# A change to a kernel

A Trainium2 kernel in Tile. Each change is traced through the code before it is run; then its result is given, and at the end why.

## The inputs

From the reference program:

~~~python
D_MODEL = 1024
BATCH = 1
SEQ = 256
DEPTH = 1
MIX_WIDTH = D_MODEL
FNET_WIDTH = MIX_WIDTH // 2
FNET_GROUPS = 4
FNET_GROUP_DIM = FNET_WIDTH // FNET_GROUPS
HEAD_DIM = 64
N_Q_HEADS = (MIX_WIDTH - FNET_WIDTH) // HEAD_DIM
N_KV_HEADS = 2
GQA_GROUP = N_Q_HEADS // N_KV_HEADS
ATTN_WIDTH = N_Q_HEADS * HEAD_DIM
KV_WIDTH = N_KV_HEADS * HEAD_DIM
IN_WIDTH = FNET_WIDTH + ATTN_WIDTH + 2 * KV_WIDTH
D_FF = 2752
GRID_W = 64
AXIS_DIM = HEAD_DIM // 2
ROPE_THETA = 10000.0
Q_BLOCK = 128
EPS = 1e-6
DEPTH_2 = 2
N_A = DEPTH_2 // 2
N_B = DEPTH_2 - N_A
CONV_W = 3
N_HEADS = 8
HEAD_DIM_2 = D_MODEL // N_HEADS
BLOCK = 256
TOPK = 3
Q_CHUNK = 32
ROT_DIM = HEAD_DIM_2 // 4
ROPE_THETA_2 = 500000.0
MEM_LEN = 256
MEM_HEADS = 4
MEM_HEAD_DIM = D_MODEL // MEM_HEADS
D_FF_2 = ((8 * D_MODEL + 3 * 256 - 1) // (3 * 256)) * 256
_drawn_inputs = setup_inputs
def setup_inputs(seed=0):
    out = dict(first_inputs(seed))
    for name, value in second_inputs(seed + 1).items():
        if name != "x":
            out[name + "_2"] = value
    return out
def setup_inputs(seed=0):
    import zlib
    import numpy as np
    out = dict(_drawn_inputs(seed))
    spreads = {}
    factors = {'fnet_b': 2.73,
     'q_norm': 8.0,
     'k_norm': 8.0,
     'norm_mem_2': 8.0,
     'norm_memkv_2': 8.0,
     'norm_ffn_2': 3.566,
     'norm_final_2': 2.799,
     'kv_norm_2': 8.0}
    for name, (base, spread) in spreads.items():
        noise = np.random.default_rng([zlib.crc32(name.encode()), seed]).standard_normal(out[name].shape)
        drawn = base * np.exp(spread * noise) if base else spread * noise
        out[name] = __import__('jax').numpy.asarray(drawn.astype(out[name].dtype))
    for name, factor in factors.items():
        out[name] = (out[name] * factor).astype(out[name].dtype)
    return out
~~~

## The kernel

This version passes the check below. Parts that the changes do not touch are left out, as marked.

~~~python
import fractions
import math
from contextlib import ExitStack
import numpy as np
import concourse.bass as bass
import concourse.tile as tile
from concourse import mybir
F32 = mybir.dt.float32
F32R = mybir.dt.float32r
BF16 = mybir.dt.bfloat16
I32 = mybir.dt.int32
AF = mybir.ActivationFunctionType
ALU = mybir.AluOpType
AX = mybir.AxisListType
PSUM = bass.MemoryType.PSUM
P = 128
T = 256
D = 1024
KB = D // P
EPS = 1e-6
# ... lines 21 to 27 stand in the diff
    "0x1.72ba440000000p-10", "0x1.46831a0000000p-11", "0x1.1f91f00000000p-12", "0x1.fa8b840000000p-14",
    "0x1.be21880000000p-15", "0x1.88ec220000000p-16", "0x1.5a0f4e0000000p-17", "0x1.30c94e0000000p-18",
]
INS = [
    "x", "ffn1_norm", "ffn1_w_gate", "ffn1_w_up", "ffn1_w_down", "mix_norm", "w_in", "fnet_w", "fnet_b",
    "q_norm", "k_norm", "w_out", "ffn2_norm", "ffn2_w_gate", "ffn2_w_up", "ffn2_w_down", "final_norm", "mem_2",
# ... lines 34 to 37 left out
def shape_constants():
    c = {}
    i = np.arange(128)
    a = 2.0 * np.pi * ((i[:, None] * i[None, :]) % 128) / 128.0
    c["dft_c"] = np.concatenate([np.cos(a), np.sin(a)], 1).astype(np.float32)
    i = np.arange(256)
    a = 2.0 * np.pi * ((i[:, None] * i[None, :]) % 256) / 256.0
    s = 1.0 / math.sqrt(256 * 128)
    c["dft_s"] = np.concatenate([np.cos(a) * s, -np.sin(a) * s], 1).astype(np.float32)
    inv = np.float32(10000.0) ** (-np.arange(0, 32, 2, dtype=np.float32) / np.float32(32))
    inv = inv.astype(np.float32)
    rows = np.repeat(np.arange(4, dtype=np.float32), 64)
    cols = np.tile(np.arange(64, dtype=np.float32), 4)
    ang = np.stack([rows[:, None] * inv[None, :], cols[:, None] * inv[None, :]], 1).astype(np.float64)
    cs, sn = np.cos(ang), np.sin(ang)
    tab = np.stack([np.stack([cs, cs], 2), np.stack([sn, -sn], 2)], 1)
    c["rope1"] = tab.reshape(256, 128).astype(np.float32)
    c["invf"] = np.array([float.fromhex(v) for v in INV_FREQ_2], np.float32).reshape(1, 16)
    k = np.arange(128)
# ... lines 57 to 62 stand in the diff
def halves(pairs):
# ... lines 64 to 70 stand in the diff
        self.xp = pool("xp")
        self.hp = pool("hp")
        self.wp = pool("wp")
        self.tp = pool("tp")
        self.kp = pool("kp")
# ... lines 76 to 86 stand in the diff
        return self.fl() if self.fill else self.bank("at", AT)
# ... lines 88 to 97 stand in the diff
            tag, bufs = "fs", 4
        elif n <= 8:
# ... lines 100 to 106 stand in the diff
        else:
            self.nc.scalar.activation(o, i, AF.Copy, scale=scale)
    def tt(self, o, a, b, op):
        self.nc.vector.tensor_tensor(o, a, b, op)
    def stt(self, o, a, s, b, op0, op1):
        self.nc.vector.scalar_tensor_tensor(o, a, s, b, op0=op0, op1=op1)
    def split(self, src, shape=(P, 2, T)):
        hi, lo = self.h(shape, F32R), self.h(shape, F32R)
        self.copy(hi, src)
        self.tt(lo, src, hi.bitcast(F32), ALU.subtract)
        return hi, lo
    def mm3(self, o, wh, wl, xh, xl, start, stop):
        mm = self.nc.tensor.matmul
        mm(o, wh, xh, start=start, stop=False, skip_group_check=True)
        mm(o, wl, xh, start=False, stop=False, skip_group_check=True)
        mm(o, wh, xl, start=False, stop=stop, skip_group_check=True)
    def row2(self, rb):
        return rb[:, None, :].to_broadcast([P, 2, T])
    def turn(self, o, i):
# ... lines 126 to 138 stand in the diff
        self.nc.sync.dma_start(r[:, :full], src[k0 * P:(k0 + full) * P, c0:c0 + ncol].rearrange("(k p) c -> p k c", p=P))
        if full == nk:
            self.copy(h_, r)
            self.tt(l, r, h_.bitcast(F32), ALU.subtract)
        else:
            self.nc.sync.dma_start(raw[64:, full, :ncol], src[(k0 + full) * P:, c0:c0 + ncol])
# ... lines 145 to 148 left out
        return hi, lo
    def form_b(self, src, c0, X, ncol=256, offs=(0, 128)):
        ps = self.mm()
        nk, n, step = len(X), 0, 2 if self.fill else 4
        for k0 in range(0, nk, step):
            m = min(step, nk - k0)
            wh, wl = self.piece(src, k0, m, c0, ncol)
            for i, o in enumerate(offs):
                for k in range(m):
                    xh, xl = X[k0 + k]
                    p0 = P - xh.shape[0]
                    n += 1
                    self.mm3(ps[:, i], wh[p0:, k, o:o + P], wl[p0:, k, o:o + P], xh, xl, n == 1, n == 2 * nk)
        return ps
    def form_a(self, src, c0, X):
        ps = self.mm()
        n, step = 0, 2 if self.fill else 4
        for k0 in range(0, KB, step):
            wh, wl = self.piece(src, k0, step, c0, 256)
            for t in range(2):
                for k in range(step):
                    xh, xl = (a[:, t * P:(t + 1) * P] for a in X[k0 + k])
                    n += 1
                    self.mm3(ps[:, t], xh, xl, wh[:, k], wl[:, k], n == 1, n == 2 * KB)
# ... lines 173 to 183 stand in the diff
            g = gain[:, 2 * q + i:2 * q + i + 1]
            self.copy(hi[:, i], src[:, i], g)
            self.stt(lo[:, i], src[:, i], g, hi[:, i].bitcast(F32), ALU.mult, ALU.subtract)
        return hi, lo
    def square(self, o, src, q, gain):
        if gain is None:
            self.nc.scalar.activation(o, src, AF.Square)
        else:
            for i in range(2):
# ... lines 193 to 199 stand in the diff
        self.square(o, src, q, gain)
        if q < 3:
            self.tt(st[0], st[0], o, ALU.add)
            return st
        return st + [o]
    def meansq(self, st):
        ps = self.at()
        n = 0
        for a in st:
            for t in range(2):
                for i in range(2):
                    n += 1
                    self.nc.tensor.matmul(ps[:, 0, t:t + 1], a[:, i, t * P:(t + 1) * P], self.rdim, start=n == 1,
                                          stop=n == 4 * len(st), skip_group_check=True)
        return ps[:, 0, :2]
    def pow_m05(self, o, i, n):
        self.nc.gpsimd.tensor_tensor(o, i, self.mhalf[:, :n], ALU.pow)
# ... lines 217 to 223 stand in the diff
        ps = self.at()
# ... lines 225 to 231 stand in the diff
        nc, d, c = self.nc, self.d, self.c
        cst = self.cst
        xr = []
        for q in range(4):
# ... lines 236 to 254 stand in the diff
        X = []
        for q in range(4):
            ps = self.at() if q % 2 else self.fl()
# ... lines 258 to 264 stand in the diff
            st = self.stat(st, q, xq)
        r = self.rstd(self.meansq(st))
        self.cur = Norm(halves(X), r, self.bcast(r))
        lst = ["mix_norm", "ffn2_norm", "final_norm", "norm_mix_2", "norm_mem_2", "norm_memkv_2", "norm_ffn_2",
               "norm_final_2", "kv_norm_2", "conv_w_2", "fnet_b"]
        sz = {n: int(np.prod(d[n].shape)) // P for n in lst}
        self.gcol = {}
        groups, used = [[], []], [0, 0]
        for n in lst:
            g = 0 if used[0] + sz[n] <= P else 1
            groups[g].append((n, used[g]))
            used[g] += sz[n]
        for g in range(2):
            row = self.t((P, P))
            for n, o in groups[g]:
                src = d[n]
                if len(src.shape) > 1:
                    src = src.rearrange({2: "a b -> (a b)", 3: "a b c -> (a b c)"}[len(src.shape)])
                nc.gpsimd.dma_start(row[o:o + sz[n], :], src.rearrange("(a b) -> a b", b=P))
# ... lines 284 to 294 stand in the diff
            ps = self.form_b(src, q * T, X)
            x = self.x[q]
            if scale is None:
                self.tt(x, ps, x, ALU.add)
            else:
                tmp = self.t()
                self.tt(tmp, ps, self.row2(scale), ALU.mult)
# ... lines 302 to 304 left out
    def ffn(self, gate, up, down, F, nxt, half):
        n = self.cur
        H = []
        for c0 in range(0, F, 256):
# ... lines 309 to 312 left out
            self.tt(g, ps, self.row2(n.rb), ALU.mult)
            s = self.t()
            self.nc.scalar.activation(s, g, AF.Silu)
            ps = self.form_b(up, c0, n.X, ncol, offs)
            hv = self.t()
            self.tt(hv, ps, s, ALU.mult)
            H.append(self.split(hv))
        H = halves(H)
        if F % P:
# ... lines 322 to 328 stand in the diff
        def __init__(self, net, gains):
            self.net, self.gains = net, gains
            self.X = [[] for _ in gains]
            self.st = None
        def feed(self, q):
            net = self.net
            for i, g in enumerate(self.gains):
                self.X[i].append(net.xg(q, net.x[q], g, "h" if i else "x"))
            self.st = net.stat(self.st, q, net.x[q])
        def finish(self):
            net = self.net
            r = net.rstd(net.meansq(self.st))
            rb = net.bcast(r)
            ns = [Norm(halves(X), r, rb) for X in self.X]
            return ns[0] if len(ns) == 1 else ns
    class JointNext(Next):
        def __init__(self, net):
            super().__init__(net, [net.g_joint])
            self.st2 = None
        def feed(self, q):
            super().feed(q)
            self.st2 = self.net.stat(self.st2, q, self.net.x[q], self.net.gcol["final_norm"])
        def finish(self):
            net = self.net
            v1 = net.s([P, 2])
# ... lines 354 to 363 stand in the diff
                if not rb1:
                    rb1.append(net.bcast(r1))
                x = net.x[q]
                for i in range(2):
                    net.stt(x[:, i], x[:, i], net.gcol["final_norm"][:, 2 * q + i:2 * q + i + 1], rb1[0], ALU.mult, ALU.mult)
            return Norm(halves(self.X[0]), r, rb, [lambda q=q: post(q) for q in range(4)])
    class FinalNext:
        def __init__(self, net):
            self.net, self.st = net, None
            self.g = net.gcol["norm_final_2"]
            self.y = []
        def feed(self, q):
# ... lines 376 to 381 left out
            for i in range(2):
                for t in range(2):
                    net.turn(ps[:, t, i * P:(i + 1) * P], y[:, i, t * P:(t + 1) * P])
# ... lines 385 to 388 left out
            self.y.append(ps)
        def finish(self):
            net = self.net
            r = net.rstd(net.meansq(self.st))
            for q, y in enumerate(self.y):
# ... lines 394 to 396 left out
                eng = net.nc.scalar if q % 2 else net.nc.sync
                eng.dma_start(net.out[0, :, q * T:(q + 1) * T].rearrange("(t p) c -> p t c", p=P), o)
    def softmax_T(self, sc, scale, causal=False):
# ... lines 400 to 402 left out
        if causal:
            for t in range(2):
                nc.vector.tensor_reduce(mx[:, t:t + 1], sc[:, t, :nk[t]], AX.X, ALU.max)
        else:
            nc.vector.tensor_reduce(mx, sc, AX.X, ALU.max)
        nb = self.s([P, 2])
        if isinstance(scale, float):
            nc.vector.tensor_scalar(nb, mx, -scale, None, op0=ALU.mult)
            scs = [scale, scale]
        else:
            self.stt(nb, mx, -1.0, scale, ALU.mult, ALU.mult)
            scs = [scale[:, 0:1], scale[:, 1:2]]
        sm = self.s([P, 2])
        p = self.h()
        for t in range(2):
            nc.scalar.activation(p[:, t, :nk[t]], sc[:, t, :nk[t]], AF.Exp, bias=nb[:, t:t + 1], scale=scs[t],
                                 accum_out=sm[:, t:t + 1])
        rs = self.s([P, 2])
        nc.vector.reciprocal(rs, sm)
# ... lines 422 to 424 left out
        for kt in range(2):
            for t in range(2):
                if kt * P < nk[t]:
                    self.turn(pt[:, kt, t * P:(t + 1) * P], p[:, t, kt * P:(kt + 1) * P])
# ... lines 429 to 435 left out
    def mixer(self, nxt):
        nc, d, c, cst = self.nc, self.d, self.c, self.cst
        n = self.cur
        X = n.X
# ... lines 440 to 444 left out
        for t in range(2):
            a = self.t()
            nc.gpsimd.dma_start(a, c["dft_s"][t * P:(t + 1) * P].rearrange("p (i c) -> p i c", i=2))
            dss.append(self.split(a))
        a = self.t((P, 4, P))
        nc.gpsimd.dma_start(a, d["fnet_w"].rearrange("g c d -> c g d"))
        fw = self.split(a, (P, 4, P))
        rp = self.t((P, 2, 2, 64))
        nc.gpsimd.dma_start(rp, c["rope1"].rearrange("(t p) (a b) -> p t a b", p=P, a=2))
        tabs = []
# ... lines 455 to 461 stand in the diff
        bias = self.gcol["fnet_b"]
        M = [None] * 4
        def fnet(q, ps):
            gh, gl = self.split(ps)
            st = []
            for g in range(2):
                o = self.mm()
                hi, lo = self.h(dt=F32R), self.h(dt=F32R)
# ... lines 470 to 472 left out
                for t in range(2):
                    self.copy(hi[:, t], o[:, t], n.r[:, t:t + 1])
                    self.stt(lo[:, t], o[:, t], n.r[:, t:t + 1], hi[:, t].bitcast(F32), ALU.mult, ALU.subtract)
                st.append((hi, lo))
# ... lines 477 to 485 left out
            mh, ml = self.split(o)
            o = self.mm()
            hi, lo = self.h(dt=F32R), self.h(dt=F32R)
            for g in range(2):
                self.mm3(o[:, g], fw[0][:, 2 * q + g], fw[1][:, 2 * q + g], mh[:, g], ml[:, g], g == 0, g == 1)
            for g in range(2):
                b = bias[:, 2 * q + g:2 * q + g + 1]
                nc.scalar.activation(hi[:, g], o[:, g], AF.Identity, bias=b)
                self.stt(lo[:, g], o[:, g], b, hi[:, g].bitcast(F32), ALU.add, ALU.subtract)
            M[q] = (hi, lo)
        def heads(ps, nh):
            w = nh * 64
            raw = self.h((P, 2, w))
            for t in range(2):
                self.copy(raw[:, t], ps[:, t, :w], n.r[:, t:t + 1])
            sq = self.t((P, 2, w))
            nc.scalar.activation(sq, raw, AF.Square)
# ... lines 503 to 508 left out
            return raw, rr
        def rope(raw, nh, tab):
            v = raw.rearrange("p t (a b) -> p t a b", b=64)
            t1, t2 = self.h((P, 2, nh * 64)), self.t((P, 2, nh * 64))
            for i, o in enumerate((t1, t2)):
                self.tt(o.rearrange("p t (a b) -> p t a b", b=64), v,
                        tab[:, :, i][:, :, None, :].to_broadcast([P, 2, nh, 64]), ALU.mult)
# ... lines 516 to 523 left out
        raw, rr = heads(kv, 2)
        kn = self.t((P, 2, P))
        self.tt(kn.rearrange("p t (a b) -> p (t a) b", b=64), raw.rearrange("p t (a b) -> p (t a) b", b=64),
                rr[:, :, None].to_broadcast([P, 4, 64]), ALU.mult)
        kr = rope(kn, 2, tabs[1])
        kps = self.at()
        for e in range(2):
            dup = self.h((P, 2, 2, 64))
            nc.vector.tensor_copy(dup, kr[:, :, None, e * 64:(e + 1) * 64].to_broadcast([P, 2, 2, 64]))
            for t in range(2):
                self.turn(kps[:, e, t * P:(t + 1) * P], dup[:, t].rearrange("p a b -> p (a b)"))
        kT = self.h()
# ... lines 536 to 542 stand in the diff
            for i in range(2):
                for t in range(2):
                    self.turn(ps[:, i, t * P:(t + 1) * P], qr[:, t, i * P:(i + 1) * P])
            qT = self.h()
            self.copy(qT, ps)
            return qT, rq
        def attend(e, qT, rq):
            o = self.mm()
            for i in range(2):
                for b in range(2):
# ... lines 553 to 556 left out
                    pT = self.softmax_T(ps, rq[:, 2 * i + b, :])
# ... lines 558 to 561 left out
        qb = qheads(768)
        f0 = self.form_b(d["w_in"], 0, X)
        attend(1, *qb)
        fnet(0, f0)
        fnet(1, self.form_b(d["w_in"], 256, X))
        self.out_proj(d["w_out"], halves(M), None, nxt)
# ... lines 568 to 574 stand in the diff
        Y = []
        for q in range(4):
            c0 = q * T
            ps = self.form_b(w, D + c0, n.X)
# ... lines 579 to 585 stand in the diff
            for i in range(2):
                j = 2 * q + i
                nc.scalar.activation(g[:, i], z[:, i, 2:], AF.Copy, scale=taps[:, 16 + j:17 + j])
                self.stt(g[:, i], z[:, i, 1:T + 1], taps[:, 8 + j:9 + j], g[:, i], ALU.mult, ALU.add)
                self.stt(g[:, i], z[:, i, 0:T], taps[:, j:j + 1], g[:, i], ALU.mult, ALU.add)
# ... lines 591 to 593 left out
            Y.append(self.split(y))
            if n.post:
                n.post[q]()
        self.out_proj(d["conv_w_out_2"][0], halves(Y), n.rb, nxt)
    def mem_load(self):
        nc, d = self.nc, self.d
        self.fill = True
# ... lines 601 to 617 stand in the diff
    def mem_kv(self, l):
        self.fill = True
        w = self.d["mem_w_kv_2"][l]
        g = self.gcol["norm_memkv_2"][:, l * 8:l * 8 + 8]
        X = halves([self.xg(q, self.memT[q], g, "m") for q in range(4)])
# ... lines 623 to 634 stand in the diff
        self.fill = False
        return K, V
    def mem_attn(self, l, nxt):
        nc, d = self.nc, self.d
# ... lines 639 to 645 stand in the diff
            ps = self.at()
            k = 0
            for t in range(2):
                for i in range(2):
                    mm(ps[:, t], q[:, i, t * P:(t + 1) * P], K[h][:, i], start=i == 0, stop=i == 1, skip_group_check=True)
            pT = self.softmax_T(ps, sc)
# ... lines 652 to 655 left out
            O.append(self.split(o))
        for h in range(4):
            ps = self.form_b(d["mem_w_q_2"][l], h * T, n.X)
            q = self.h()
            self.copy(q, ps)
            attend(h, q)
# ... lines 662 to 674 stand in the diff
        parts = []
        for _ in range(6):
            e = fractions.Fraction(2) ** (math.floor(math.log2(float(two_pi))) - 11)
            q = math.floor(two_pi / e) * e
            parts.append(float(q))
            two_pi -= q
        shp = [P, 2, 16]
        magic = 1.5 * 2.0 ** 23
        for _ in range(2):
            q = self.s(shp)
            nc.vector.tensor_scalar(q, a, 1.0 / (2.0 * math.pi), magic, op0=ALU.mult, op1=ALU.add)
            k = self.s(shp)
            nc.vector.tensor_scalar(k, q, magic, None, op0=ALU.subtract)
            kh = self.s(shp, F32R)
            nc.vector.tensor_copy(kh, k)
            kl = self.s(shp)
            self.tt(kl, k, kh.bitcast(F32), ALU.subtract)
            for pt in parts:
                for kk in (kh.bitcast(F32), kl):
                    b = self.s(shp)
                    self.stt(b, kk, -pt, a, ALU.mult, ALU.add)
                    a = b
        lim = 3.1415925
        r = self.s(shp)
        nc.vector.tensor_scalar(r, a, lim, -lim, op0=ALU.min, op1=ALU.max)
        m = self.s(shp)
# ... lines 701 to 715 stand in the diff
        mm = nc.tensor.matmul
        nkv, nq = self.cur
        r = nq.r
        def turned(w, c0, X):
            ps = self.form_a(w, c0, X)
            a = self.h()
# ... lines 722 to 725 left out
            for x in range(2):
                tab = lambda b: b[:, :, None, :].to_broadcast([P, 2, 2, 16])
                self.tt(tc_[:, :, :, x], v[:, :, :, x], tab(self.cos2), ALU.mult)
                self.tt(ts_[:, :, :, x], v[:, :, :, x], tab(self.sin2), ALU.mult)
# ... lines 730 to 732 left out
            for i in range(2):
                for t in range(2):
                    self.turn(ps[:, i, t * P:(t + 1) * P], a[:, t, i * P:(i + 1) * P])
# ... lines 736 to 739 left out
        def attend(qT, kT, V):
            o = self.mm()
            for i in range(2):
                ps = self.at()
                mm(ps[:, 0, :P], qT[:, i, :P], kT[:, i, :P], start=True, stop=False, skip_group_check=True)
                mm(ps[:, 0, :P], self.identb, self.cmask, start=False, stop=True, skip_group_check=True)
                mm(ps[:, 1], qT[:, i, P:], kT[:, i], start=True, stop=False, skip_group_check=True)
                mm(ps[:, 1, P:], self.identb, self.cmask, start=False, stop=True, skip_group_check=True)
# ... lines 748 to 751 left out
            O.append(self.split(o))
# ... lines 753 to 760 left out
    def dump(self, name):
        if name in self.dbg:
            for q in range(4):
                self.nc.gpsimd.dma_start(self.dbg[name][q * T:(q + 1) * T].rearrange("(i p) t -> p i t", p=P), self.x[q])
    def build(self):
        d = self.d
        self.setup()
        g = self.gcol
        N = lambda *gs: Net.Next(self, list(gs))
# ... lines 770 to 790 left out
            self.mem_attn(1, N(l("norm_ffn_2", 1)))
        def s8():
            self.ffn(gu[1][:, :FF], gu[1][:, FF:], d["ffn_w_down_2"][1], FF, Net.FinalNext(self), False)
        for i, f in enumerate((s0, s1, s2, s3, s4, s5, s6, s7, s8)):
            if i > self.upto:
# ... lines 796 to 801 stand in the diff
    nc = bacc.Bacc("TRN2", target_bir_lowering=False, num_devices=1)
    arrays = {}
    def dram(name, a):
        arrays[name] = a
        return nc.dram_tensor(name, a.shape, mybir.dt.from_np(a.dtype), kind="ExternalInput").ap()
    d = {n: dram(f"in_{n}_dram", np.ascontiguousarray(inputs[n])) for n in INS}
    c = {n: dram(f"const_{n}_dram", a) for n, a in shape_constants().items()}
    out = nc.dram_tensor("out_0_dram", (1, T, D), F32, kind="ExternalOutput").ap()
    with tile.TileContext(nc, **TCK) as tc:
# ... lines 811 to 814 left out
~~~

## The check

Each version is built for the chip and then run in the instruction-level simulator with its race detector on. The run must end, and the outputs must be finite and agree with the reference within bounds. A version can fail by a data race, a semaphore race, a deadlock, NaN or inf, wrong values, a read of memory that it has not written, or a refusal by the build. The simulator fills memory that was never written with NaN and refuses most reads of bytes that still belong to an earlier tile. Tile gives a tile its slot at its first write; tiles of one tag take their slots in the order in which the code first writes them, while other ready work may be reordered; a deadlock over slots is found when the kernel is built.

## Change 1, to the kernel above

~~~diff
--- before.py
+++ after.py
@@ -21,7 +21,8 @@
 NEG = -3.0e38
 MM, AT, FL = 3, 3, 2
 TB, WR = 5, 5
-TCK = dict(schedule_with_timeline_sim=True)
+HOLD = 0.5
+TCK = dict()
 INV_FREQ_2 = [
     "0x1.0000000000000p+0", "0x1.c2ef760000000p-2", "0x1.8d275e0000000p-3", "0x1.5dc95a0000000p-4",
     "0x1.3411900000000p-5", "0x1.0f53860000000p-6", "0x1.ddee9c0000000p-8", "0x1.a4ee400000000p-9",
@@ -57,6 +58,261 @@
     c["causal"] = np.where(k[None, :] <= k[:, None], 0.0, NEG).astype(np.float32)
     c["ident"] = np.eye(128, dtype=np.float32)
     return c
+ENGINES = ("sync", "tensor", "vector", "scalar", "gpsimd")
+DMA_NS_PER_BYTE = 1.0 / 360.0
+TABLES = {AF.Silu: 1, AF.Exp: 2, AF.Sin: 3}
+class Buf:
+    def __init__(self, plan, pool, shape, dt, tag, bufs, psum):
+        self.plan, self.pool, self.shape, self.dt, self.tag, self.bufs, self.psum = plan, pool, shape, dt, tag, bufs, psum
+        self.key = (id(pool), tag)
+        self.parts = shape[1] if not psum and len(shape) > 2 and shape[1] <= 4 else 1
+        self.writer = [None] * self.parts
+        self.readers = [[] for _ in range(self.parts)]
+        self.tile = None
+        self.ops = 0
+        self.turn = None
+        self.slot = None
+    def view(self):
+        return View(self, self.plan.proto(self.shape, self.dt), (), None)
+    def place(self):
+        if self.tile is None:
+            tag = f"{self.tag}_{self.slot}"
+            self.tile = self.pool.tile(list(self.shape), self.dt, name=self.plan.name(tag), tag=tag, bufs=1)
+        return self.tile
+class View:
+    def __init__(self, buf, ap, chain, part):
+        self.buf, self.ap, self.chain, self.part = buf, ap, chain, part
+        self.shape, self.dtype = ap.shape, ap.dtype
+    def _then(self, name, *a, **k):
+        part = self.part
+        if name == "__getitem__" and not self.chain and self.buf.parts > 1 and isinstance(a[0], tuple) and len(a[0]) > 1:
+            part = a[0][1]
+        return View(self.buf, getattr(self.ap, name)(*a, **k), self.chain + ((name, a, k),), part)
+    def __getitem__(self, i):
+        return self._then("__getitem__", i)
+    def rearrange(self, p, **k):
+        return self._then("rearrange", p, **k)
+    def to_broadcast(self, s):
+        return self._then("to_broadcast", s)
+    def bitcast(self, dt):
+        return self._then("bitcast", dt)
+    def parts(self):
+        r = range(self.buf.parts)
+        if self.part is None:
+            return r
+        return (self.part,) if isinstance(self.part, int) else r[self.part]
+    def real(self):
+        ap = self.buf.place()
+        for name, a, k in self.chain:
+            ap = getattr(ap, name)(*a, **k)
+        return ap
+class Op:
+    __slots__ = ("i", "eng", "method", "args", "kw", "preds", "succs", "wait", "ready", "dur", "done", "allocs", "bufs", "prio",
+                 "table", "nbytes", "start")
+def free_size(v):
+    n = 1
+    for x in v.shape[1:]:
+        n *= x
+    return n
+class Engine:
+    def __init__(self, plan, name):
+        self.plan, self.name = plan, name
+    def __getattr__(self, method):
+        def call(*args, **kw):
+            self.plan.record(self.name, method, args, kw)
+        return call
+class Plan:
+    def __init__(self, nc):
+        import concourse.bacc as bacc
+        self.real = nc
+        self.scratch = bacc.Bacc("TRN2", target_bir_lowering=False, num_devices=1)
+        self.protos = {}
+        self.ops = []
+        self.n = 0
+        self.offset = 0
+        self.queues = {}
+        for e in ENGINES:
+            setattr(self, e, Engine(self, e))
+    def name(self, s):
+        self.n += 1
+        return f"{s}_{self.n}"
+    def proto(self, shape, dt):
+        k = (tuple(shape), str(dt))
+        if k not in self.protos:
+            self.protos[k] = self.scratch.dram_tensor(f"proto{len(self.protos)}", tuple(shape), dt, kind="ExternalInput").ap()
+        return self.protos[k]
+    def tile(self, pool, shape, dt, tag, bufs, psum=False):
+        return Buf(self, pool, tuple(shape), dt, tag, bufs, psum).view()
+    def cost(self, op, outs, ins):
+        o = outs[0] if outs else None
+        e, m = op.eng, op.method
+        if m == "dma_start":
+            return {"sync": 565, "scalar": 667, "gpsimd": 1050}[e]
+        n = free_size(o)
+        psum = any(v.buf.psum for v in ins)
+        if e == "tensor":
+            if m == "transpose":
+                return 109
+            rate = 4.0 if ins[1].dtype == F32 else 4.0 if ins[1].dtype == F32R and n < 256 else 1.0
+            return rate * (n / 2.4) + 2.3 if n > 8 else 55
+        if e == "scalar":
+            t = (51 if psum else 93) + n / 1.2
+            for k in ("scale", "bias", "accum_out"):
+                t += 93 if isinstance(op.kw.get(k), View) else 0
+            return t
+        if e == "gpsimd":
+            return 300 + 165 * n if n <= 32 else 200 + 2 * n
+        if m == "tensor_reduce":
+            n = free_size(ins[0])
+        fast = m in ("tensor_copy", "tensor_scalar") and not psum
+        t = 68 + n / (1.92 if fast else 0.96)
+        if m in ("tensor_scalar", "scalar_tensor_tensor") and len(ins) > (1 if m == "tensor_scalar" else 2):
+            t += 62
+        return t + (8 * n if m == "reciprocal" else 0)
+    def record(self, eng, method, args, kw):
+        op = Op()
+        op.i, op.eng, op.method, op.args, op.kw = len(self.ops), eng, method, args, kw
+        vs = [a for a in list(args) + list(kw.values()) if isinstance(a, View)]
+        first = args[0]
+        outs = [first] if isinstance(first, View) else []
+        if isinstance(kw.get("accum_out"), View):
+            outs.append(kw["accum_out"])
+        ins = [v for v in vs if not any(v is o for o in outs)]
+        op.preds, op.succs, op.allocs = {}, [], []
+        op.prio = op.i + self.offset
+        op.table = TABLES.get(args[2], 0) if method == "activation" else 0
+        op.nbytes = 0
+        if method == "dma_start":
+            v = (outs or ins)[0]
+            op.nbytes = v.shape[0] * free_size(v) * 4
+        op.dur = self.cost(op, outs, ins)
+        def after(p):
+            if p is not None and p is not op:
+                op.preds[p.i] = p
+        for v in ins:
+            for k in v.parts():
+                after(v.buf.writer[k])
+                v.buf.readers[k].append(op)
+        for v in outs:
+            b = v.buf
+            if b.turn is None:
+                q = self.queues.setdefault(b.key, [b.bufs, 0, 0])
+                b.turn = q[1]
+                q[1] += 1
+                op.allocs.append(b)
+            for k in v.parts():
+                after(b.writer[k])
+                for p in b.readers[k]:
+                    after(p)
+                b.writer[k], b.readers[k] = op, []
+        op.bufs = {id(v.buf): v.buf for v in vs}
+        for b in op.bufs.values():
+            b.ops += 1
+        self.ops.append(op)
+    def latency(self, a, b):
+        if a.method == "dma_start":
+            return 0
+        if a.eng == b.eng:
+            return 0 if a.eng == "tensor" else 130
+        if b.eng == "tensor":
+            return 250
+        return {"tensor": 197, "vector": 130, "scalar": 148, "gpsimd": 75}.get(a.eng, 100)
+    def schedule(self):
+        import heapq
+        ops = self.ops
+        for op in ops:
+            op.wait, op.ready = len(op.preds), 0.0
+            for p in op.preds.values():
+                p.succs.append(op)
+        free = {k: list(range(q[0])) for k, q in self.queues.items()}
+        turn = {k: 0 for k in self.queues}
+        pending = {e: [] for e in ENGINES}
+        avail = {e: [] for e in ENGINES}
+        until = {e: 0.0 for e in ENGINES}
+        events = [0.0]
+        frees = []
+        dma_free, table = 0.0, 0
+        left = {}
+        last = {}
+        for op in ops:
+            if not op.wait:
+                heapq.heappush(pending[op.eng], (0.0, op.prio, op.i))
+        count = 0
+        order = []
+        while events:
+            now = heapq.heappop(events)
+            while events and events[0] <= now:
+                heapq.heappop(events)
+            while frees and frees[0][0] <= now:
+                b = heapq.heappop(frees)[2]
+                free[b.key].append(b.slot)
+            moved = True
+            while moved:
+                moved = False
+                for e in ENGINES:
+                    if until[e] > now:
+                        continue
+                    p, a = pending[e], avail[e]
+                    while p and p[0][0] <= now:
+                        _, pr, i = heapq.heappop(p)
+                        heapq.heappush(a, (pr, i))
+                    skipped, pick = [], None
+                    while a and len(skipped) < 24:
+                        pr, i = heapq.heappop(a)
+                        op = ops[i]
+                        if all(free[b.key] and turn[b.key] == b.turn for b in op.allocs):
+                            pick = op
+                            break
+                        skipped.append((pr, i))
+                    for x in skipped:
+                        heapq.heappush(a, x)
+                    if pick is None:
+                        continue
+                    op = pick
+                    if op.dur > 500 and e in ("vector", "scalar"):
+                        soon = [r for r, pr, _ in p if pr < op.prio and r < now + HOLD * op.dur]
+                        if soon:
+                            heapq.heappush(a, (op.prio, op.i))
+                            heapq.heappush(events, min(soon))
+                            continue
+                    moved = True
+                    for b in op.allocs:
+                        b.slot = free[b.key].pop(0)
+                        turn[b.key] += 1
+                    dur = op.dur
+                    if op.table and op.table != table:
+                        dur += 1283
+                        table = op.table
+                    op.start = now
+                    until[e] = now + dur
+                    op.done = now + dur
+                    if op.nbytes:
+                        dma_free = max(dma_free, now + 1150) + op.nbytes * DMA_NS_PER_BYTE
+                        op.done = dma_free + 900
+                    heapq.heappush(events, until[e])
+                    order.append(op)
+                    count += 1
+                    for b in op.bufs.values():
+                        k = id(b)
+                        left[k] = left.get(k, b.ops) - 1
+                        last[k] = max(last.get(k, 0.0), op.done)
+                        if not left[k]:
+                            heapq.heappush(frees, (last[k] + 150, k, b))
+                            heapq.heappush(events, last[k] + 150)
+                    for s in op.succs:
+                        s.wait -= 1
+                        s.ready = max(s.ready, op.done + self.latency(op, s))
+                        if not s.wait:
+                            heapq.heappush(pending[s.eng], (s.ready, s.prio, s.i))
+                            heapq.heappush(events, s.ready)
+        assert count == len(ops), (count, len(ops))
+        self.time = max(op.done for op in order)
+        return order
+    def issue(self, order):
+        real = lambda a: a.real() if isinstance(a, View) else a
+        for op in order:
+            f = getattr(getattr(self.real, op.eng), op.method)
+            f(*[real(a) for a in op.args], **{k: real(v) for k, v in op.kw.items()})
 class Norm:
     def __init__(self, X, r, rb, post=()):
         self.X, self.r, self.rb, self.post = X, r, rb, list(post)
@@ -64,7 +320,7 @@
     return [(h[:, i], l[:, i]) for h, l in pairs for i in range(2)]
 class Net:
     def __init__(self, ctx, tc, d, c, out, dbg=None, upto=99):
-        self.tc, self.nc, self.d, self.c, self.out, self.dbg = tc, tc.nc, d, c, out, dbg or {}
+        self.tc, self.nc, self.d, self.c, self.out, self.dbg = tc, Plan(tc.nc), d, c, out, dbg or {}
         self.upto = upto
         pool = lambda name, **k: ctx.enter_context(tc.tile_pool(name=name, bufs=1, **k))
         self.cst = pool("cst")
@@ -76,11 +332,12 @@
         self.ps = pool("ps", space=PSUM)
         self.n = 0
         self.fill = False
-    def nm(self, s):
-        self.n += 1
-        return f"{s}_{self.n}"
+    def new(self, pool, shape, dt, tag, bufs=1, psum=False):
+        return self.nc.tile(pool, shape, dt, tag, bufs, psum)
+    def const(self, shape, tag, dt=F32):
+        return self.new(self.cst, shape, dt, tag)
     def bank(self, tag, bufs):
-        return self.ps.tile([P, 2, T], F32, name=self.nm(tag), tag=tag, bufs=bufs)
+        return self.new(self.ps, [P, 2, T], F32, tag, bufs, True)
     def mm(self):
         return self.fl() if self.fill else self.bank("mm", MM)
     def at(self):
@@ -88,10 +345,10 @@
     def fl(self):
         return self.bank("fl", FL)
     def h(self, shape=(P, 2, T), dt=F32):
-        return self.hp.tile(list(shape), dt, name=self.nm("h"), tag="h", bufs=23)
+        return self.new(self.hp, shape, dt, "h", 23)
     def t(self, shape=(P, 2, T), dt=F32):
         tag, bufs = ("ft", 1) if self.fill else ("t", TB)
-        return self.tp.tile(list(shape), dt, name=self.nm("t"), tag=tag, bufs=bufs)
+        return self.new(self.tp, shape, dt, tag, bufs)
     def s(self, shape, dt=F32):
         n = int(np.prod(shape[1:]))
         if self.fill:
@@ -100,7 +357,7 @@
             tag, bufs = "s8", 24
         else:
             tag, bufs = "s32", 8
-        return self.tp.tile(list(shape), dt, name=self.nm("s"), tag=tag, bufs=bufs)
+        return self.new(self.tp, shape, dt, tag, bufs)
     def copy(self, o, i, scale=None):
         if scale is None:
             self.nc.scalar.activation(o, i, AF.Copy)
@@ -126,13 +383,13 @@
         self.nc.tensor.transpose(o, i, self.ident)
     def piece(self, src, k0, nk, c0, ncol):
         if self.fill:
-            raw = self.wp.tile([P, 2, T], F32, name=self.nm("fr"), tag="fr", bufs=3)
-            hi = self.wp.tile([P, 2, T], F32R, name=self.nm("fh"), tag="fh", bufs=2)
-            lo = self.wp.tile([P, 2, T], F32R, name=self.nm("fo"), tag="fo", bufs=2)
+            raw = self.new(self.wp, [P, 2, T], F32, "fr", 3)
+            hi = self.new(self.wp, [P, 2, T], F32R, "fh", 2)
+            lo = self.new(self.wp, [P, 2, T], F32R, "fo", 2)
         else:
-            raw = self.wp.tile([P, 4, T], F32, name=self.nm("wr"), tag="wr", bufs=WR)
-            hi = self.wp.tile([P, 4, T], F32R, name=self.nm("wh"), tag="wh", bufs=3)
-            lo = self.wp.tile([P, 4, T], F32R, name=self.nm("wl"), tag="wl", bufs=3)
+            raw = self.new(self.wp, [P, 4, T], F32, "wr", WR)
+            hi = self.new(self.wp, [P, 4, T], F32R, "wh", 3)
+            lo = self.new(self.wp, [P, 4, T], F32R, "wl", 3)
         rows = src.shape[0]
         full = min(nk, (rows - k0 * P) // P)
         r, h_, l = raw[:, :nk, :ncol], hi[:, :nk, :ncol], lo[:, :nk, :ncol]
@@ -173,11 +430,11 @@
         return ps
     def xg(self, q, src, gain, slots="x"):
         if slots == "x":
-            hi = self.xp.tile([P, 2, T], F32R, name=self.nm("xh"), tag=f"xh{q}", bufs=1)
-            lo = self.xp.tile([P, 2, T], F32R, name=self.nm("xl"), tag=f"xl{q}", bufs=1)
+            hi = self.new(self.xp, [P, 2, T], F32R, f"xh{q}", 1)
+            lo = self.new(self.xp, [P, 2, T], F32R, f"xl{q}", 1)
         elif slots == "m":
-            hi = self.kp.tile([P, 2, T], F32R, name=self.nm("mh"), tag=f"mh{q}", bufs=1)
-            lo = self.kp.tile([P, 2, T], F32R, name=self.nm("ml"), tag=f"ml{q}", bufs=1)
+            hi = self.new(self.kp, [P, 2, T], F32R, f"mh{q}", 1)
+            lo = self.new(self.kp, [P, 2, T], F32R, f"ml{q}", 1)
         else:
             hi, lo = self.h(dt=F32R), self.h(dt=F32R)
         for i in range(2):
@@ -193,7 +450,7 @@
                 self.nc.scalar.activation(o[:, i], src[:, i], AF.Square, scale=gain[:, 2 * q + i:2 * q + i + 1])
     def stat(self, st, q, src, gain=None):
         if q == 0:
-            acc = self.tp.tile([P, 2, T], F32, name=self.nm("acc"), tag="facc" if self.fill else "acc", bufs=1 if self.fill else 2)
+            acc = self.new(self.tp, [P, 2, T], F32, "facc" if self.fill else "acc", 1 if self.fill else 2)
             self.square(acc, src, q, gain)
             return [acc]
         o = self.t()
@@ -217,7 +474,7 @@
     def rstd(self, v):
         e = self.s([P, 2])
         self.nc.vector.tensor_scalar(e, v, EPS, None, op0=ALU.add)
-        r = self.s([P, 2]) if self.fill else self.tp.tile([P, 2], F32, name=self.nm("r"), tag="r", bufs=6)
+        r = self.s([P, 2]) if self.fill else self.new(self.tp, [P, 2], F32, "r", 6)
         self.pow_m05(r, e, 2)
         return r
     def bcast(self, r):
@@ -225,7 +482,7 @@
         dg = self.t((P, 2, P))
         self.tt(dg, self.ident[:, None, :].to_broadcast([P, 2, P]), r[:, :, None].to_broadcast([P, 2, P]), ALU.mult)
         self.nc.tensor.matmul(ps[:, 0], self.ones, dg.rearrange("p a b -> p (a b)"), start=True, stop=True)
-        rb = self.tp.tile([P, T], F32, name=self.nm("rb"), tag="frb" if self.fill else "rb", bufs=1 if self.fill else 4)
+        rb = self.new(self.tp, [P, T], F32, "frb" if self.fill else "rb", 1 if self.fill else 4)
         self.copy(rb, ps[:, 0])
         return rb
     def setup(self):
@@ -236,19 +493,19 @@
             raw = self.h()
             nc.sync.dma_start(raw, d["x"][0, :, q * T:(q + 1) * T].rearrange("(t p) c -> p t c", p=P))
             xr.append(raw)
-        self.ident = cst.tile([P, P], F32, name="ident")
+        self.ident = self.const([P, P], "ident", F32)
         nc.scalar.dma_start(self.ident, c["ident"])
-        g0 = cst.tile([8, P], F32, name="g0")
+        g0 = self.const([8, P], "g0", F32)
         nc.scalar.dma_start(g0, d["ffn1_norm"].rearrange("(a b) -> a b", b=P))
-        self.ones = cst.tile([P, P], F32, name="ones")
+        self.ones = self.const([P, P], "ones", F32)
         nc.vector.memset(self.ones, 1.0)
-        self.rdim = cst.tile([P, 1], F32, name="rdim")
+        self.rdim = self.const([P, 1], "rdim", F32)
         nc.vector.memset(self.rdim, 1.0 / D)
-        self.mhalf = cst.tile([P, 32], F32, name="mhalf")
+        self.mhalf = self.const([P, 32], "mhalf", F32)
         nc.vector.memset(self.mhalf, -0.5)
         ps = self.at()
         nc.tensor.transpose(ps[:, 0, :8], g0, self.ident[:8, :8])
-        self.g_ffn1 = cst.tile([P, 8], F32, name="g_ffn1")
+        self.g_ffn1 = self.const([P, 8], "g_ffn1", F32)
         nc.vector.tensor_copy(self.g_ffn1, ps[:, 0, :8])
         self.x = []
         st = None
@@ -258,7 +515,7 @@
             for i in range(2):
                 for t in range(2):
                     self.turn(ps[:, i, t * P:(t + 1) * P], xr[q][:, t, i * P:(i + 1) * P])
-            xq = self.xp.tile([P, 2, T], F32, name=f"x{q}")
+            xq = self.new(self.xp, [P, 2, T], F32, f"x{q}")
             nc.vector.tensor_copy(xq, ps)
             self.x.append(xq)
             X.append(self.xg(q, xq, self.g_ffn1))
@@ -284,11 +541,11 @@
             ps = self.fl()
             u = used[g]
             nc.tensor.transpose(ps[:, 0, :u], row[:u, :], self.ident[:u, :u])
-            col = cst.tile([P, u], F32, name=f"gcol{g}")
+            col = self.const([P, u], f"gcol{g}", F32)
             nc.vector.tensor_copy(col, ps[:, 0, :u])
             for n, o in groups[g]:
                 self.gcol[n] = col[:, o:o + sz[n]]
-        self.g_joint = cst.tile([P, 8], F32, name="g_joint")
+        self.g_joint = self.const([P, 8], "g_joint", F32)
         self.tt(self.g_joint, self.gcol["final_norm"], self.gcol["norm_mix_2"][:, 0:8], ALU.mult)
     def out_proj(self, src, X, scale, nxt):
         for q in range(4):
@@ -322,7 +579,7 @@
             H[-1] = tuple(a[64:] for a in H[-1])
         rb = n.rb
         if half:
-            rb = self.tp.tile([P, T], F32, name=self.nm("rb"), tag="rb", bufs=4)
+            rb = self.new(self.tp, [P, T], F32, "rb", 4)
             self.nc.vector.tensor_scalar(rb, n.rb, 0.5, None, op0=ALU.mult)
         self.out_proj(down, H, rb, nxt)
     class Next:
@@ -354,10 +611,10 @@
             net.nc.vector.tensor_scalar(v1, net.meansq(self.st), EPS, None, op0=ALU.add)
             v = net.s([P, 2])
             net.stt(v, v1, EPS, net.meansq(self.st2), ALU.mult, ALU.add)
-            r = net.tp.tile([P, 2], F32, name=net.nm("r"), tag="r", bufs=6)
+            r = net.new(net.tp, [P, 2], F32, "r", 6)
             net.pow_m05(r, v, 2)
             rb = net.bcast(r)
-            r1 = net.tp.tile([P, 2], F32, name=net.nm("r"), tag="r", bufs=6)
+            r1 = net.new(net.tp, [P, 2], F32, "r", 6)
             net.pow_m05(r1, v1, 2)
             rb1 = []
             def post(q):
@@ -455,7 +712,7 @@
         for nme in ("q_norm", "k_norm"):
             g = self.t((P, 64))
             nc.gpsimd.dma_start(g, bass.AP(tensor=d[nme].tensor, offset=d[nme].offset, ap=[[0, P], [1, 64]]))
-            o = cst.tile([P, 2, 2, 64], F32, name=self.nm("rope"))
+            o = self.const([P, 2, 2, 64], "rope_" + nme, F32)
             self.tt(o.rearrange("p t a b -> p (t a) b"), rp.rearrange("p t a b -> p (t a) b"),
                     g[:, None, :].to_broadcast([P, 4, 64]), ALU.mult)
             tabs.append(o)
@@ -536,7 +793,7 @@
         self.copy(kT, kps)
         def qheads(c0):
             raw, rr = heads(self.form_a(d["w_in"], c0, X), 4)
-            rq = self.tp.tile([P, 4, 2], F32, name=self.nm("rq"), tag="rq", bufs=2)
+            rq = self.new(self.tp, [P, 4, 2], F32, "rq", 2)
             nc.vector.tensor_scalar(rq, rr.rearrange("p (t a) -> p a t", t=2), 0.125, None, op0=ALU.mult)
             qr = rope(raw, 4, tabs[0])
             ps = self.at()
@@ -568,7 +825,7 @@
     def conv(self, nxt):
         nc, d = self.nc, self.d
         n = self.cur
-        rb2 = self.tp.tile([P, T], F32, name=self.nm("rb"), tag="rb", bufs=4)
+        rb2 = self.new(self.tp, [P, T], F32, "rb", 4)
         self.tt(rb2, n.rb, n.rb, ALU.mult)
         w = d["conv_w_in_2"][0]
         taps = self.gcol["conv_w_2"]
@@ -579,7 +836,7 @@
             a = self.t()
             self.tt(a, ps, self.row2(rb2), ALU.mult)
             ps = self.form_b(w, 2 * D + c0, n.X)
-            z = self.tp.tile([P, 2, T + 2], F32, name=self.nm("z"), tag="z", bufs=1)
+            z = self.new(self.tp, [P, 2, T + 2], F32, "z", 1)
             nc.vector.memset(z[:, :, :2], 0.0)
             self.tt(z[:, :, 2:], ps, a, ALU.mult)
             g = self.t()
@@ -601,17 +858,17 @@
         self.memT = []
         st = None
         for q in range(4):
-            raw = self.wp.tile([P, 2, T], F32, name=self.nm("mr"), tag="fr", bufs=3)
+            raw = self.new(self.wp, [P, 2, T], F32, "fr", 3)
             nc.sync.dma_start(raw, d["mem_2"][0, :, q * T:(q + 1) * T].rearrange("(t p) c -> p t c", p=P))
             ps = self.fl()
             for i in range(2):
                 for t in range(2):
                     self.turn(ps[:, i, t * P:(t + 1) * P], raw[:, t, i * P:(i + 1) * P])
-            m = self.kp.tile([P, 2, T], F32, name=f"memT{q}")
+            m = self.new(self.kp, [P, 2, T], F32, f"memT{q}")
             self.copy(m, ps)
             self.memT.append(m)
             st = self.stat(st, q, m)
-        self.mr = self.cst.tile([P, 2], F32, name="mem_r")
+        self.mr = self.const([P, 2], "mem_r", F32)
         nc.vector.tensor_copy(self.mr, self.rstd(self.meansq(st)))
         self.mrb = self.bcast(self.mr)
         self.fill = False
@@ -623,12 +880,12 @@
         K, V = [], []
         for h in range(4):
             ps = self.form_b(w, h * T, X)
-            k = self.kp.tile([P, 2, T], F32, name=self.nm("mk"), tag=f"mk{h}", bufs=1)
+            k = self.new(self.kp, [P, 2, T], F32, f"mk{h}", 1)
             self.tt(k, ps, self.row2(self.mrb), ALU.mult)
             K.append(k)
         for h in range(4):
             ps = self.form_a(w, D + h * T, X)
-            v = self.kp.tile([P, 2, T], F32, name=self.nm("mv"), tag=f"mv{h}", bufs=1)
+            v = self.new(self.kp, [P, 2, T], F32, f"mv{h}", 1)
             for t in range(2):
                 self.copy(v[:, t], ps[:, t], self.mr[:, t:t + 1])
             V.append(v)
@@ -639,7 +896,7 @@
         mm = nc.tensor.matmul
         K, V = self.mem_kv(l)
         n = self.cur
-        sc = self.tp.tile([P, 2], F32, name=self.nm("r"), tag="r", bufs=6)
+        sc = self.new(self.tp, [P, 2], F32, "r", 6)
         nc.vector.tensor_scalar(sc, n.r, 1.0 / 16, None, op0=ALU.mult)
         O = []
         def attend(h, q):
@@ -662,13 +919,13 @@
         self.out_proj(d["mem_w_o_2"][l], halves(O), None, nxt)
     def rope_tables(self):
         nc, d, c, cst = self.nc, self.d, self.c, self.cst
-        pi = cst.tile([P, 2], I32, name="pos_i")
+        pi = self.const([P, 2], "pos_i", I32)
         nc.gpsimd.dma_start(pi, d["positions_2"].rearrange("o (t p) -> p (o t)", p=P))
-        pf = cst.tile([P, 2], F32, name="pos_f")
+        pf = self.const([P, 2], "pos_f", F32)
         nc.vector.tensor_copy(pf, pi)
-        iv = cst.tile([P, 16], F32, name="invf")
+        iv = self.const([P, 16], "invf", F32)
         nc.gpsimd.dma_start(iv, bass.AP(tensor=c["invf"].tensor, offset=c["invf"].offset, ap=[[0, P], [1, 16]]))
-        a = cst.tile([P, 2, 16], F32, name="ang")
+        a = self.const([P, 2, 16], "ang", F32)
         for t in range(2):
             nc.vector.tensor_scalar(a[:, t], iv, pf[:, t:t + 1], None, op0=ALU.mult)
         two_pi = 2 * fractions.Fraction(31415926535897932384626433832795028841971693993751, 10 ** 49)
@@ -701,15 +958,15 @@
         self.stt(m, r, -1.0, r, ALU.mult, ALU.min)
         m2 = self.s(shp)
         nc.vector.tensor_scalar(m2, m, math.pi / 2, None, op0=ALU.add)
-        self.sin2 = cst.tile(shp, F32, name="sin2")
-        self.cos2 = cst.tile(shp, F32, name="cos2")
+        self.sin2 = self.const(shp, "sin2", F32)
+        self.cos2 = self.const(shp, "cos2", F32)
         nc.scalar.activation(self.sin2, r, AF.Sin)
         nc.scalar.activation(self.cos2, m2, AF.Sin)
         cm = self.t((P, P))
         nc.gpsimd.dma_start(cm, c["causal"])
-        self.cmask = cst.tile([P, P], BF16, name="cmask")
+        self.cmask = self.const([P, P], "cmask", BF16)
         nc.vector.tensor_copy(self.cmask, cm)
-        self.identb = cst.tile([P, P], BF16, name="identb")
+        self.identb = self.const([P, P], "identb", BF16)
         nc.vector.tensor_copy(self.identb, self.ident)
     def moba(self, nxt):
         nc, d = self.nc, self.d
@@ -796,6 +1053,9 @@
                 break
             f()
             self.dump(f"x{i}")
+        order = self.nc.schedule()
+        with self.tc.manual_schedule():
+            self.nc.issue(order)
 def kernel(**inputs):
     import concourse.bacc as bacc
     from concourse.bass_utils import run_bass_kernel_spmd as run
~~~

### Trace

Step 1. The hunks in order.
- Constants: `TCK` loses the timeline-sim flag; `HOLD = 0.5` is added.
- New `Buf`, `View`, `Op`, `Engine`, `Plan`: all engine calls are recorded, given a dependence graph, list-scheduled, then replayed.
- `Net.__init__`: `self.nc` becomes a `Plan`. `nm` goes; `new` and `const` appear.
- `bank`, `h`, `t`, `s`, `piece`, `xg`, `stat`, `rstd`, `bcast`: same tags, shapes and counts, now through `new`.
- `setup`, `ffn`, `JointNext`, `mixer`, `conv`, `rope_tables`: constants and rows through `const`/`new`, each constant under its own tag.
- `mem_load`, `mem_kv`, `mem_attn`: the kp tags `memT{q}`, `mk{h}`, `mv{h}`; `mh{q}`, `ml{q}` come from `xg` with "m".
- `build`: `schedule()`, then `issue(order)` inside `manual_schedule()`.

Step 2. Space and names. `place` makes tag `f"{self.tag}_{self.slot}"` with `bufs=1`, so 23 "h" slots become at most `h_0` to `h_22`, each no larger than the old maximum. PSUM tags stay 3 + 3 + 2 = 8 banks of [P, 2, 256] fp32, 2 KiB each. The two rope gains take `"rope_" + nme`, so they no longer meet under one tag. Space does not grow.

Step 3. Do views yield the right operands? `_then` applies each method to a DRAM prototype of the same shape and appends to `chain`; `real` repeats the chain on the real tile. `xh.shape[0]` in `form_b` still reads 64 for the cut last piece. DRAM operands are plain APs, not `View`, and pass through `real` unchanged. Nothing is lost here.

Step 4. Are in-place operands tracked? `self.tt(st[0], st[0], o, ALU.add)` has the same object as out and in, so it is dropped from `ins`; the out loop still does `after(b.writer[k])` and `after(p)` for its readers. `self.stt(g[:, i], ..., g[:, i], ...)` has two view objects and takes both paths. Closed by the out loop.

Step 5. Accumulation in PSUM. `self.parts` is 1 when `psum` is true, so every matmul into a bank follows the previous writer. In `form_b` the `n == 1` start therefore stays first. The Trainium skill's PSUM page says a `first_mm` clears bits over the whole bank in the written quadrants; since the chain is total within a bank tile, no second start moves ahead of the first group's adds.

Step 6. SBUF parts. `hi` of [P, 2, 256] gets `parts = 2`. `hi[:, i]` has an empty chain and a tuple index, so `part = i`. Record the writes in `xg`:
- i = 0: `self.copy(hi[:, 0], src[:, 0], g)`. `b.turn is None`, so a turn is taken and `op.allocs.append(b)`. `writer[0]` becomes this op.
- i = 1: `self.copy(hi[:, 1], src[:, 1], g)`. `b.turn` is set, so `allocs` stays empty. The loop `for k in v.parts()` visits only k = 1; `b.writer[1]` is None and `readers[1]` is empty.

So the second write has predecessors only for the source and gain. Does anything else order it after the allocating write? `schedule` tests `all(free[b.key] and turn[b.key] == b.turn for b in op.allocs)`, which over an empty list is True. A blocked allocating op goes to `skipped`, and the loop takes the next ready op, up to 24 blocked ones. Nothing holds the second write back.

Step 7. Does it happen with real buffers? `mem_kv` runs for l = 0 and l = 1, `mh0` to `mh3` having `bufs` 1. Queue `mh0`: turn 0 for l = 0, turn 1 for l = 1. Both read `self.memT[q]` and `norm_memkv_2` gains, both written before either layer's X. Hence, by predecessors, l = 1's copies become ready when l = 0's do.
- l = 0, q = 0: `hi[:, 0]` takes the only slot; `turn` becomes 1, `free` empty. `hi[:, 1]` follows.
- l = 1, q = 0, `hi[:, 0]`: `turn` matches 1 but `free` is empty until layer 0's last matmul on `mh0`. Skipped.
- l = 1, q = 0, `hi[:, 1]`: no `allocs`, picked at the first moment ScalarE has nothing of lower priority ready.
- q = 3 repeats the case.
There are only four blocked `hi` copies of this kind, below the 24 limit. The layer-0 readers are eight formed blocks over K and V, each waiting for weight DMAs through three "fr" slots, so ScalarE has idle moments long before the slot frees. The 500 ns hold does not stop a 256-column copy: its cost is 93 + 213 + 93 = 399 ns. `self.offset` is 0 in the printed class; no printed line changes it.

Step 8. Is the slot number missing at that point? The replay starts after `schedule` ends, so `b.slot` is 0 by then. `place` therefore makes the tag `mh0_0`, the same tag as layer 0's tile, with `bufs=1`. The number is valid, but the order is not: the replay asks for a second tile in a one-slot tag and writes it while layer-0 matmuls on the first tile still come later in `order`.

Step 9. What follows in the replay? Tile gives the slot at the first write, here layer 1's `hi[:, 1]` copy on ScalarE. The previous tile's release depends on all its accessors, among them matmuls standing later. Those matmuls need `fh` pieces, which `piece` produces by `self.copy(h_, r)`, on ScalarE too, for weights not yet split. They stand behind the blocked copy in ScalarE's strict FIFO queue. The copy needs the release, the release needs the matmuls, and they need later copies. That is a cycle over a slot. Because the order is manual, nothing printed would move the copy back.

Step 10. Other places of the same kind. `heads` writes `raw[:, t]`, `fnet` writes `hi[:, t]` and `hi[:, g]`, and `mem_kv` writes `v[:, t]`, each with an unguarded second half. Softmax's `p[:, t, ...]` is chained through `sm`, a two-dimensional buffer with one part, so t = 1 follows t = 0. `xh{q}` in the ffn is mostly free when `x[q]` lands, since all H come from its readers.

Step 11. Could `schedule` itself stop short? `left` counts every op of a buffer, the allocating one included, so a slot is never freed before it is assigned. `count == len(ops)` need not fail, so the early write reaches the replay.

Step 12. Weighing. The whole-tile writers and PSUM chains hold. The unallocated second half does not, and for `mh{q}` in layer 1 nearly every timing of the model reaches it. The first symptom expected is a slot wait that cannot be met, found when the kernel is built. A stale read would need Tile to hand over the slot early, which its release rule denies; a different builder refusal is a smaller chance. The forecast is a deadlock.

Verdict before the run: it deadlocks (chance of passing: 14 in 100).

### Result

The version deadlocked.

~~~text
DeadlockException: Deadlock detected!
Tile mh0_0_1140_7037 (needed by I-7038, InstActivation from kernel.py::315) is waiting for a slot of tag 'mh0_0' of pool 'kp' (bufs=1); all of that tag's slots are held by mh0_0_1121_6983.
Tile fr_0_1156_7093 (needed by I-7094, InstDMACopy from kernel.py::315) is waiting for a slot of tag 'fr_0' of pool 'wp' (bufs=1); all of that tag's slots are held by fr_0_1115_6970.
If the tiles on a line above must be live at the same time, raise bufs= for their tag or give some of them another tag.
  line 1070, in kernel: with tile.TileContext(nc, **TCK) as tc:
~~~

## Trying a fix

Steps 6 to 9 found it: `mh0_0_1140_7037` is layer 1's tile, first written by the unguarded half at I-7038, while `mh0_0_1121_6983` still has readers. `fr_0_1156_7093` waits behind `fr_0_1115_6970`. Every later write needs the allocating op as predecessor, in `record`, covering all tags.

~~~diff
--- before.py
+++ after.py
@@ -73,4 +73,5 @@
         self.turn = None
         self.slot = None
+        self.first = None
     def view(self):
         return View(self, self.plan.proto(self.shape, self.dt), (), None)
@@ -201,4 +202,6 @@
                 q[1] += 1
                 op.allocs.append(b)
+                b.first = op
+            after(b.first)
             for k in v.parts():
                 after(b.writer[k])
~~~

Every write of a buffer now follows the op that takes its slot, and that op follows all accesses of the slot's previous buffer, so the replayed order has no slot cycle. The same edge covers `raw`, `v` and `hi` elsewhere. It adds no tile and no space, and all edges point to earlier ops, so the graph stays acyclic. What remains is a fault that the deadlock hid, in left-out lines or in the replay. Chance of passing: 86 in 100.

The patched version passed the check.

The run confirms the build and the simulated run; the patched version was not run on a chip. The patch cures the fault but orders more than needed: "Every later write needs the allocating op as predecessor" overstates it, since `b.slot` is set at issue. In `xg`, the copy into `hi[:, 1]` is now planned only after the modelled completion of the copy into `hi[:, 0]`, where its issue would do. The message does not say which half I-7038 is; the code does. Only the two copies of `xg` write an `mh0` tile by an activation, and the first of them enters `order` only after every access of the previous tile.

## Why change 1 failed

The deciding rule is from the code: `place` and the turn test hold only if no op on a buffer enters `order` before the op that takes its slot, and with the split into `parts` no edge ensured it. Before the change Tile's own ordering kept first writes of a tag in code order, and each waited for the old tile's release.

On a chip. The build stops while the instructions are being ordered, so no program exists and nothing reaches a chip.

The trace in hindsight. The cause was reached: Steps 6 to 9 decided it. The message names tag `mh0_0` and an activation, as Step 8 and Step 7 had it; Step 9's link through the pieces agrees with the `fr_0` line.

One side remark is false. Step 2: "so they no longer meet under one tag". The earlier `name=self.nm("rope")` gave each table its own name, and both stay live in a one-slot pool of a kernel that passed, so they never met.

Step 10's other unguarded halves were not tested one by one; the patched version does not have them, since its edge covers the writes of every buffer. Step 10's "mostly free" for `xh{q}` was not tested by the runs, but its reason holds in the code: `out_proj` reads all of H before it writes `x[q]`.

To carry over. When a hand-written scheduler splits a tile's dependences by part, check that every op touching the tile, not only the one that takes its turn, waits until a slot is assigned.
